# A change to a kernel

A Trainium2 kernel in raw Bass. Each change is traced through the code before it is run; then its result is given, and at the end why.

## The inputs

From the reference program:

~~~python
D_MODEL = 1024
BATCH = 1
SEQ = 256
DEPTH = 1
MEM_LEN = 256
EPS = 1e-6
S5_WIDTH = 512
S5_GROUP = 16
S5_GROUPS = S5_WIDTH // S5_GROUP
S5_STATE = 64
SGU_WIDTH = 1024
SGU_HEADS = 8
SGU_HEAD_DIM = SGU_WIDTH // SGU_HEADS
CHUNK = 128
XATTN_HEADS = 4
XATTN_HEAD_DIM = D_MODEL // XATTN_HEADS
D_FF = ((8 * D_MODEL // 3 + 255) // 256) * 256
OFF_U = S5_WIDTH
OFF_V = OFF_U + SGU_WIDTH
OFF_GA = OFF_V + SGU_WIDTH
OFF_GB = OFF_GA + D_MODEL
IN_COLS = OFF_GB + D_MODEL
DEPTH_2 = 2
HEAD_DIM = 64
NA_HEADS = 8
NA_WIDTH = NA_HEADS * HEAD_DIM
GRID_W = 64
NA_KH_MAX = 8
NA_KW = 16
NA_QCOLS = 16
NA_KCOLS = NA_QCOLS + NA_KW
SW_HEADS = 8
SW_KV_HEADS = 2
SW_GROUP = SW_HEADS // SW_KV_HEADS
SW_WIDTH = SW_HEADS * HEAD_DIM
SW_KV_WIDTH = SW_KV_HEADS * HEAD_DIM
SW_WINDOW = 128
SW_BLOCK = 128
ROT_DIM = HEAD_DIM // 4
ROPE_THETA = 500000.0
OFF_QNA = NA_WIDTH
OFF_KNA = 2 * NA_WIDTH
OFF_VNA = 3 * NA_WIDTH
OFF_QSW = OFF_VNA + SW_WIDTH
OFF_KSW = OFF_QSW + SW_KV_WIDTH
def setup_inputs(seed=0):
    out = dict(first_inputs(seed))
    for name, value in second_inputs(seed + 1).items():
        if name != "x":
            out[name + "_2"] = value
    return out
def setup_inputs(seed=0):
    import zlib
    import numpy as np
    out = dict(_drawn_inputs(seed))
    spreads = {}
    factors = {'mix_norm_g': 4.813,
     's5_lam_re': 64.0,
     's5_lam_im': 25.248,
     's5_log_step': 28.939,
     's5_b_re': 40.496,
     's5_b_im': 40.928,
     's5_c_re': 40.96,
     's5_c_im': 40.208,
     'sgu_ln_g': 8.0,
     'sgu_ln_b': 8.0,
     'sgu_bias': 7.67,
     'xattn_norm_g': 8.0,
     'mem_norm_g': 8.0,
     'ffn_norm_g': 4.039,
     'final_norm_g': 2.759,
     'emb_ln_g_2': 2.87,
     'emb_ln_b_2': 2.811,
     'b_gate_2': 8.0,
     'na_rpb_2': 8.0,
     'sw_sink_2': 8.0,
     'w_branch_na_2': 3.361,
     'w_branch_sw_2': 4.879,
     'w_out_2': 2.759}
    for name, (base, spread) in spreads.items():
        noise = np.random.default_rng([zlib.crc32(name.encode()), seed]).standard_normal(out[name].shape)
        drawn = base * np.exp(spread * noise) if base else spread * noise
        out[name] = __import__('jax').numpy.asarray(drawn.astype(out[name].dtype))
    for name, factor in factors.items():
        out[name] = (out[name] * factor).astype(out[name].dtype)
    return out
~~~

## The kernel

This version passes the check below. Parts that the changes do not touch are left out, as marked.

~~~python
from contextlib import ExitStack
import numpy as np
import concourse.bass as bass
from concourse import mybir
P = 128
TOK = 256
TB = TOK // P
D = 1024
KD = D // P
SLOTS = 7
CHUNK_F = 2048
BANKS = 8
BF = 512
ALU = mybir.AluOpType
ACT = mybir.ActivationFunctionType
F32 = mybir.dt.float32
I32 = mybir.dt.int32
AX_X = mybir.AxisListType.X
S5_G, S5_P, S5_C = 32, 64, 16
PAIRS = S5_G // 2
BLK = 2 * PAIRS
FF_STEPS = 2816 // 256
MOE_E = 8
MOE_PER = 3584 // 256
MOE_STEPS = MOE_E * MOE_PER
ALPHA = 4.0 ** 0.25
EPS = 1e-6
LN_EPS = 1e-5
XSCALE = 256.0 ** -0.5
HSCALE = 64.0 ** -0.5
NORMS = ("x", "mem", "zv", "xattn", "ffn", "final", "emb", "ln1_0", "ln2_0", "ln1_1", "ln2_1")
def ffn_chunks(name, steps):
    out = [("k8", name + "_gate", 0), ("k8", name + "_up", 0)]
    for s in range(1, steps):
        out += [("k8", name + "_gate", s), ("k8", name + "_up", s), ("k2", name + "_down", s - 1)]
    return out + [("k2", name + "_down", steps - 1)]
def plan_chunks():
    c = [("k8", "w_in", i) for i in range(18)]
    c += [("k8", "w_k", i) for i in range(4)] + [("k8", "w_v", i) for i in range(4)]
    c += [("k8", "w_proj_b", i) for i in range(4)]
    c += [("k4", "s5_w_glu", 0)] + [("k4", "w_proj_a", i) for i in range(2)]
    c += [("k8", w, i) for w in ("w_out", "w_q", "w_xo") for i in range(4)]
    c += ffn_chunks("ffn", FF_STEPS)
    for layer in range(2):
        c += [("k8", f"w_in_{layer}", i) for i in range(17)]
        c += [("k4", f"w_na_{layer}", i) for i in range(2)] + [("k4", f"w_sw_{layer}", i) for i in range(2)]
        c += [("k8", f"w_out_{layer}", i) for i in range(4)]
        c += ffn_chunks("dense", FF_STEPS) if layer == 0 else ffn_chunks("moe", MOE_STEPS)
    return c
def plan_units():
    u = []
    def add(name, n):
        u.extend((name, i) for i in range(n))
    add("t_x", 4)
    add("t_mem", 4)
    add("xa", 2)
    add("zv", 4)
    add("t_b", 4)
    add("bu", BLK)
    add("zu", 4)
    add("ga", 4)
    add("gb", 4)
    add("k", 4)
    add("v", 4)
    add("sgu", 4)
    add("pb", 4)
    add("y", 4)
    add("glu", 2)
    add("pa", 4)
    add("out", 4)
    add("t_xattn", 4)
    add("q", 4)
    attention_units(u, "x", 4)
    add("xo", 4)
    add("t_ffn", 4)
    for m in range(2):
        add(f"t_in{m}", 4)
        add(f"projb{m}", 5)
        add(f"qk{m}", 4)
        add(f"ga{m}", 4)
        add(f"t_sw{m}", 3)
        add(f"gb{m}", 4)
        attention_units(u, f"na{m}", 8)
        attention_units(u, f"sw{m}", 8)
        add(f"bna{m}", 4)
        add(f"bsw{m}", 4)
        add(f"out{m}", 4)
        add(f"t_mid{m}", 4)
    add("router", 1)
    add("cb", 4)
    return u
def attention_units(u, name, heads):
    for i in range(heads + 2):
        if i < heads:
            u.append((name + "_s", i))
        if 0 <= i - 1 < heads:
            u.append((name + "_t", i - 1))
        if 0 <= i - 2 < heads:
            u.append((name + "_o", i - 2))
CHUNKS = plan_chunks()
CHUNK_AT = {c: n for n, c in enumerate(CHUNKS)}
UNITS = plan_units()
UNIT_AT = {u: n for n, u in enumerate(UNITS)}
assert len(CHUNKS) % SLOTS == 0 and len(CHUNK_AT) == len(CHUNKS) and len(UNIT_AT) == len(UNITS)
def build(nc, a, out, stop=None):
    with ExitStack() as ctx:
        def sb(name, shape, dt=F32):
            return ctx.enter_context(nc.sbuf_tensor(name, shape, dt))
        def sem(name):
            return ctx.enter_context(nc.semaphore(name))
        ring = sb("ring", [P, SLOTS, CHUNK_F])
        big = sb("big", [P, 16384])
# ... lines 113 to 117 left out
        r_ga = sb("r_ga", [P, 2048])
        r_gb = sb("r_gb", [P, 2048])
        r_k = sb("r_k", [P, 2048])
        r_v = sb("r_v", [P, 2048])
        uT = sb("uT", [P, 4, TOK])
        sguT = sb("sguT", [P, 8, P])
        ident = sb("ident", [P, P])
# ... lines 125 to 139 left out
        rsum = sb("rsum", [P, 2, TB])
        esink = sb("esink", [P, 2, TB])
        rt = sb("rt", [P, 12, TB, 8])
        ones = sb("ones", [P, P])
        psum = ctx.enter_context(nc.psum_tensor("psum", [P, BANKS, BF], F32))
        def view(region, lo, size, pat, **kw):
            return region[:, lo:lo + size].rearrange(pat, **kw)
# ... lines 147 to 163 left out
        v_t = view(r_v, 0, 2048, "p (b d) -> p b d", b=TB)
        ygT = memT[:, 0:4, :]
        yaT = memT[:, 4:8, :]
        sbias = sb("sbias", [1, 8 * P])
        prob = view(r_zv, 0, 1024, "p (n b m) -> p n b m", n=2, b=TB)
        probT = view(r_zv, 1024, 1024, "p (n b l) -> p n b l", n=2, b=TB)
        logit = uT[:, :, :].rearrange("p a t -> p (a t)").rearrange("p (n b m) -> p n b m", n=2, b=TB)
        qT = zuT
        oT = xT
        silu = view(r_zu, 0, 1024, "p (n m) -> p n m", n=2)
        hT = view(r_zu, 1024, 1024, "p (n j t) -> p n j t", n=2, j=2)
        comb = view(r_ga, 0, 2048, "p (e t) -> p e t", e=MOE_E)
        cdiag = view(r_v, 0, 2048, "p (n m) -> p n m", m=P)
        nabias = [view(big, 4096 * m, 4096, "p (h b m) -> p h b m", h=8, b=TB) for m in range(2)]
        bc = view(big, 8192, 7168, "p (n d) -> p n d", d=D)
        swmask = big[:, 15360:15872].rearrange("p (b m) -> p b m", b=TB)
        rope = big[:, 15872:15904].rearrange("p (b c f) -> p b c f", b=TB, c=2)
        wr = big[:, 15904:15968].rearrange("p (k e) -> p k e", e=8)
        qk_t = view(r_gb, 0, 1536, "p (b d) -> p b d", b=TB)
        rtmp = view(r_zv, 0, 2048, "p (n b m) -> p n b m", n=8, b=TB)
        qnT = view(r_zu, 0, 1024, "p (k t) -> p k t", t=TOK)
        knT = view(r_zu, 1024, 1024, "p (k t) -> p k t", t=TOK)
# ... lines 186 to 191 left out
        slot_full = [sem(f"slot_full{i}") for i in range(SLOTS)]
        chunk_used = sem("chunk_used")
        bank_full = [sem(f"bank_full{i}") for i in range(BANKS)]
        bank_free = [sem(f"bank_free{i}") for i in range(BANKS)]
        loads = {n: sem("ld_" + n) for n in (
            "x", "mem", "ident", "gains", "prm", "b", "lnv", "sgu", "sbias", "s5d", "cw", "bgate", "sink",
            "nab", "bc0", "bcn", "consts")}
# ... lines 199 to 216 left out
        g_full = sem("gate_full")
        u_full = sem("up_full")
        silu_ready = sem("silu_ready")
        hT_ready = sem("hT_ready")
        moe_scaled = sem("moe_scaled")
        down_done = sem("down_done")
        acc_free = sem("acc_free")
        qk_roped = sem("qk_roped")
        rexp_in = sem("rexp_in")
        rexp_out = sem("rexp_out")
        diag_ready = sem("diag_ready")
        ones_ready = sem("ones_ready")
        out_ready = sem("out_ready")
        stored = sem("stored")
        def bank(u):
            return psum[:, UNIT_AT[u] % BANKS, :]
        def open_unit(pe, u):
            n = UNIT_AT[u]
            if n >= BANKS:
                pe.wait_ge(bank_free[n % BANKS], n // BANKS)
        def close_unit(last, u):
            last.then_inc(bank_full[UNIT_AT[u] % BANKS], 1)
        def take_unit(eng, u):
            n = UNIT_AT[u]
            eng.wait_ge(bank_full[n % BANKS], n // BANKS + 1)
        def free_unit(last, u):
            last.then_inc(bank_free[UNIT_AT[u] % BANKS], 1)
        def evacuated(eng, u):
            n = UNIT_AT[u]
            eng.wait_ge(bank_free[n % BANKS], n // BANKS + 1)
        def halves(ap):
            return ap.rearrange("p (b c) -> p b c", b=2)
# ... lines 249 to 256 left out
        def sink_col(m, i):
            head = i // 2 + 4 * (i % 2)
            return sink[:, m, head:head + 1]
        block = ctx.enter_context(nc.Block())
        @block.sync
        def _(sp):
            for j in range(SLOTS):
                sp.dma_start(ring[:, j, :], a["stream"][j, :, :]).then_inc(slot_full[j], 16)
            with sp.Fori(1, len(CHUNKS) // SLOTS) as r:
                for j in range(SLOTS):
                    sp.wait_ge(chunk_used, r * SLOTS - SLOTS + j + 1)
                    sp.dma_start(ring[:, j, :], a["stream"][bass.ds(r * SLOTS + j, 1), :, :]
                                 .rearrange("a p f -> (a p) f")).then_inc(slot_full[j], 16)
        @block.gpsimd
        def _(pool):
            for q in range(4):
                take_unit(pool, ("y", q))
            for m in range(2):
                pool.dma_start(nabias[m], a["na_bias"][m]).then_inc(loads["nab"], 16)
            for n in range(7):
                pool.dma_start(bc[:, n, :], a["bc"][n:n + 1, :].to_broadcast([P, D])).then_inc(loads["bc0"], 16)
            pool.dma_start(swmask, a["sw_mask"]).then_inc(loads["consts"], 16)
            pool.dma_start(rope, a["rope"]).then_inc(loads["consts"], 16)
            pool.dma_start(wr, a["router"]).then_inc(loads["consts"], 16)
            for n in range(4):
                pool.wait_ge(xn_ready, 5 + n // 2)
                pool.dma_start(bc[:, 3 + n, :], a["bc"][7 + n:8 + n, :].to_broadcast([P, D])
                               ).then_inc(loads["bcn"], 16)
        @block.tensor
        def _(pe):
            def weights(c):
                n = CHUNK_AT[c]
                pe.wait_ge(slot_full[n % SLOTS], 16 * (n // SLOTS + 1))
                k = {"k8": KD, "k4": 4, "k2": 2}[c[0]]
                return ring[:, n % SLOTS, :].rearrange("p (k c) -> p k c", k=k)
            def release(first, chunk):
                if CHUNK_AT[chunk] > 0:
                    first.then_inc(chunk_used, 1)
# ... lines 295 to 372 left out
            def gate_up(name, s):
                for o, part, full in ((0, "_gate", g_full), (1, "_up", u_full)):
                    product_gu(2 * (s % 2) + o, weights(("k8", name + part, s)), full)
            def product_gu(b, w, full):
                for j in range(2):
                    for k in range(KD):
                        last = nc.tensor.matmul(psum[:, b, j * TOK:(j + 1) * TOK], w[:, k, j * P:(j + 1) * P],
                                                xT[:, k, :], start=(k == 0), stop=(k == KD - 1))
                        if j == k == 0:
                            last.then_inc(chunk_used, 1)
                last.then_inc(full, 1)
            def down(s, w, first, final):
                for k in range(2):
                    for b in range(TB):
                        for c in range(2):
                            last = nc.tensor.matmul(psum[:, 4 + 2 * b + c, :], hT[:, s % 2, k, b * P:(b + 1) * P],
                                                    w[:, k, c * 512:(c + 1) * 512],
                                                    start=(first and k == 0), stop=(final and k == 1),
                                                    skip_group_check=True)
                            if k == b == c == 0:
                                last.then_inc(chunk_used, 1)
                last.then_inc(down_done, 1)
            def all_banks_free(next_unit):
                n = next_unit
                for b in range(BANKS):
                    used = (n - b + BANKS - 1) // BANKS
                    if used > 0:
                        pe.wait_ge(bank_free[b], used)
            def ffn(name, steps, next_unit):
                f0 = ff0[name]
                all_banks_free(next_unit)
                for s in range(steps + 1):
                    if s < steps:
                        if s >= 2:
                            pe.wait_ge(hT_ready, f0 + s - 1)
                        gate_up(name, s)
                    if s >= 1:
                        pe.wait_ge(hT_ready, f0 + s)
                        down(s - 1, weights(("k2", name + "_down", s - 1)), s == 1, s == steps)
# ... lines 412 to 548 left out
                evacuated(pe, (f"t_mid{m}", 3))
                if m == 0:
                    ffn("dense", FF_STEPS, UNIT_AT[("t_in1", 0)])
            pe.wait_ge(loads["consts"], 48)
            open_unit(pe, ("router", 0))
            for b in range(TB):
                for k in range(KD):
                    last = nc.tensor.matmul(bank(("router", 0))[:, b * 8:(b + 1) * 8], xT[:, k, b * P:(b + 1) * P],
                                            wr[:, k, :], start=(k == 0), stop=(k == KD - 1))
            close_unit(last, ("router", 0))
            pe.wait_ge(diag_ready, 1)
            for u in range(4):
                open_unit(pe, ("cb", u))
                for n in range(4):
                    last = nc.tensor.matmul(bank(("cb", u))[:, n * P:(n + 1) * P], ones[:, :],
                                            cdiag[:, 4 * u + n, :], start=True, stop=True)
                close_unit(last, ("cb", u))
            all_banks_free(len(UNITS))
            f0 = ff0["moe"]
            c0 = CHUNK_AT[("k8", "moe_gate", 0)]
            assert c0 % SLOTS == 0
            gate_up("moe", 0)
            def moe_step(par, n, rnd, hr, first):
                if not first:
                    pe.wait_ge(hT_ready, hr - 1)
                for o, full in ((0, g_full), (1, u_full)):
                    pe.wait_ge(slot_full[(n + o) % SLOTS], rnd(n + o))
                    product_gu(2 * par + o, ring[:, (n + o) % SLOTS, :].rearrange("p (k c) -> p k c", k=KD), full)
                pe.wait_ge(hT_ready, hr)
                pe.wait_ge(slot_full[(n + 2) % SLOTS], rnd(n + 2))
                down(1 - par, ring[:, (n + 2) % SLOTS, :].rearrange("p (k c) -> p k c", k=2), first, False)
            r0 = c0 // SLOTS
            moe_step(1, 2, lambda n: 16 * (r0 + n // SLOTS + 1), f0 + 1, True)
            turns = (MOE_STEPS - 2) // 14
            with pe.Fori(0, turns) as t:
                for i in range(14):
                    moe_step(i % 2, 5 + 3 * i, lambda n: t * (16 * 6) + 16 * (r0 + n // SLOTS + 1),
                             t * 14 + (f0 + 2 + i), False)
            for s in range(2 + 14 * turns, MOE_STEPS):
                moe_step(s % 2, 3 * s - 1, lambda n: 16 * (r0 + n // SLOTS + 1), f0 + s, False)
            pe.wait_ge(hT_ready, f0 + MOE_STEPS)
            down(MOE_STEPS - 1, weights(("k2", "moe_down", MOE_STEPS - 1)), False, True)
        @block.scalar
        def _(act):
            def load(dst, src, name):
                act.dma_start(dst, src).then_inc(loads[name], 16)
# ... lines 595 to 599 left out
            load(b_raw, a["s5_b"], "b")
            load(ln_v, a["sgu_ln"].rearrange("(o a) d -> o a d", o=1).to_broadcast([P, 2, D]), "lnv")
            load(sguT[:, :, :], a["sgu_w"], "sgu")
            load(sbias[:, :], a["sgu_bias"], "sbias")
            load(s5d[:, :], a["s5_d"], "s5d")
            load(bgate[:, :, :], a["b_gate"], "bgate")
            load(sink[:, :, :], a["sink"].rearrange("(o a) d -> o a d", o=1).to_broadcast([P, 2, 8]), "sink")
            stds = [0]
            def std():
                stds[0] += 1
                act.wait_ge(var_ready, stds[0])
                nc.scalar.activation(sd[:, :], ve[:, :], ACT.Sqrt).then_inc(std_ready, 1)
# ... lines 612 to 623 left out
            def out_of(u, dst, func):
                take_unit(act, u)
                free_unit(nc.scalar.activation(dst, halves(bank(u)), func), u)
# ... lines 627 to 692 left out
                out_of(("k", i), kT[:, 2 * i:2 * i + 2, :], ACT.Copy)
            for i in range(4):
                out_of(("v", i), v_t[:, :, i * 256:(i + 1) * 256], ACT.Copy)
            for q in range(4):
                evacuated(act, ("y", q))
                nc.scalar.activation(ygT[:, q, :], ygT[:, q, :], ACT.Gelu_apprx_tanh).then_inc(yg_ready, 1)
            for i in range(2):
# ... lines 700 to 753 left out
                    std()
            act.wait_ge(rexp_in, 1)
            nc.scalar.activation(rt[:, 8, :, 0], rt[:, 7, :, 0], ACT.Exp).then_inc(rexp_out, 1)
            for u in range(4):
                out_of(("cb", u), comb[:, 2 * u:2 * u + 2, :], ACT.Copy)
            f0 = ff0["moe"]
            for s in range(2):
                act.wait_ge(g_full, f0 + s + 1)
                nc.scalar.activation(silu[:, s, :], psum[:, 2 * s, :], ACT.Silu).then_inc(silu_ready, 1)
            with act.Fori(1, MOE_STEPS // 2) as t:
                for s in range(2):
                    act.wait_ge(g_full, t * 2 + (f0 + s + 1))
                    act.wait_ge(hT_ready, t * 2 + (f0 + s - 1))
                    nc.scalar.activation(silu[:, s, :], psum[:, 2 * s, :], ACT.Silu).then_inc(silu_ready, 1)
            std()
            act.wait_ge(out_ready, 1)
            act.dma_start(out.rearrange("a (b p) d -> p (a b) d", p=P), h[:, :, :]).then_inc(stored, 16)
            act.wait_ge(stored, 16)
        @block.vector
        def _(dve):
            V = nc.vector
            steps = [0]
            def link(ins):
                steps[0] += 1
                ins.then_inc(dve_step, 1)
                dve.wait_ge(dve_step, steps[0])
# ... lines 780 to 797 left out
            def scaled(dst, src, ready):
                for b in range(TB):
                    last = V.tensor_scalar(dst[:, b, :], src[:, b, :], rstd[:, b:b + 1], None, ALU.mult)
                last.then_inc(ready, 1)
            def layer_norm(x, g, b_, eps):
                stats(x, False, eps)
                for b in range(TB):
                    last = V.tensor_scalar(x[:, b, :], x[:, b, :], mv[:, b, 0:1], rstd[:, b:b + 1],
                                           ALU.subtract, ALU.mult)
                link(last)
                for b in range(TB):
                    last = V.tensor_tensor(x[:, b, :], x[:, b, :], g, ALU.mult)
                link(last)
                for b in range(TB):
                    last = V.tensor_tensor(x[:, b, :], x[:, b, :], b_, ALU.add)
                return last
# ... lines 814 to 862 left out
                    V.tensor_tensor(hT[:, s % 2, :, :], halves(silu[:, s % 2, :]), halves(psum[:, 2 * (s % 2) + 1, :]),
                                    ALU.mult).then_inc(hT_ready, 1)
            def add_sums(n, alpha=None):
                dve.wait_ge(down_done, (FF_STEPS, 2 * FF_STEPS, 2 * FF_STEPS + MOE_STEPS)[n - 1])
                for b in range(TB):
                    for c in range(2):
                        hs = h[:, b, c * 512:(c + 1) * 512]
                        acc = psum[:, 4 + 2 * b + c, :]
                        if alpha is None:
                            last = V.tensor_tensor(hs, hs, acc, ALU.add)
                        else:
                            last = V.scalar_tensor_tensor(hs, hs, alpha, acc, ALU.mult, ALU.add)
                last.then_inc(acc_free, 1)
                dve.wait_ge(acc_free, n)
# ... lines 877 to 884 left out
            LR, LI, LS, STEP, X, KF, R, H, KI, ER = range(10)
            ANG, KA, MAG, NR, ARE, AIM, CRE, CIM, T1, T2 = 12, 10, 11, 13, 14, 15, 16, 17, 18, 19
            SN, SH = 20, 21
# ... lines 888 to 970 left out
                    def at(o):
                        return states[:, bass.ds(t * per + (j + o), 1), :, :].rearrange("p a r k -> p (a r) k")
# ... lines 973 to 1034 left out
            layer_norm(h, bc[:, 1, :], bc[:, 2, :], LN_EPS).then_inc(xn_ready, 1)
            dve.wait_ge(xn_ready, 4)
            dve.wait_ge(loads["nab"], 32)
            dve.wait_ge(loads["consts"], 48)
            dve.wait_ge(loads["sink"], 16)
            for m in range(2):
                evacuated(dve, (f"projb{m}", 4))
# ... lines 1042 to 1103 left out
            link(V.tensor_scalar(den, ex, 1.0, None, ALU.add))
            link(V.reciprocal(w1, den))
            link(V.tensor_tensor(w2, ex, w1, ALU.mult))
            V.tensor_tensor(f1, f1, w1.to_broadcast([P, TB, 8]), ALU.mult)
            link(V.tensor_tensor(f2, f2, w2.to_broadcast([P, TB, 8]), ALU.mult))
            link(V.tensor_tensor(f1, f1, f2, ALU.add))
            for e in range(MOE_E):
                for b in range(TB):
                    last = V.tensor_scalar(cdiag[:, 2 * e + b, :], ident[:, :], f1[:, b, e:e + 1], None, ALU.mult)
            last.then_inc(diag_ready, 1)
            f0 = ff0["moe"]
            evacuated(dve, ("cb", 3))
            def moe_mul(s, n, e_comb, first):
                dve.wait_ge(silu_ready, n + 1)
                sl = halves(silu[:, s % 2, :])
                V.tensor_tensor(sl, sl, e_comb, ALU.mult).then_inc(moe_scaled, 1)
                dve.wait_ge(u_full, n + 1)
                if not first:
                    dve.wait_ge(down_done, n - 1)
                dve.wait_ge(moe_scaled, n - f0 + 1)
                V.tensor_tensor(hT[:, s % 2, :, :], sl, halves(psum[:, 2 * (s % 2) + 1, :]),
                                ALU.mult).then_inc(hT_ready, 1)
            with dve.Fori(0, MOE_E) as e:
                for s in range(MOE_PER):
                    cb = comb[:, bass.ds(e, 1), :].to_broadcast([P, 2, TOK])
                    moe_mul(s, e * MOE_PER + (f0 + s), cb, False)
            add_sums(3, ALPHA)
            last = layer_norm(h, bc[:, 5, :], bc[:, 6, :], LN_EPS)
            last.then_inc(out_ready, 1)
def weight_stream(w):
    out = np.empty((len(CHUNKS), P, CHUNK_F), np.float32)
    for n, (kind, name, i) in enumerate(CHUNKS):
        m = w[name]
        if m.ndim == 3:
            per = MOE_PER
            m, i = m[i // per], i % per
        if kind == "k2":
            out[n] = m[256 * i:256 * i + 256].reshape(2, P, D).transpose(1, 0, 2).reshape(P, CHUNK_F)
        else:
            k, cols = (KD, 256) if kind == "k8" else (4, 512)
            part = m[:, cols * i:cols * (i + 1)]
            out[n] = part.reshape(k, P, cols).transpose(1, 0, 2).reshape(P, CHUNK_F)
    return out
def pair_heads():
    return np.concatenate([np.arange(64) + 64 * hd for i in range(4) for hd in (i, i + 4)])
def na_bias_layout(rpb):
    q, k = np.arange(TOK)[:, None], np.arange(TOK)[None, :]
    qr, qc, kr, kc = q // 64, q % 64, k // 64, k % 64
    start = np.clip(qc - 8, 0, 48)
    valid = (kc >= start) & (kc < start + 16)
    dr, dc = kr - qr + 7, np.clip(kc - qc + 15, 0, 30)
    out = np.where(valid[None], rpb[:, dr, dc], np.float32(-1e30))
    return out.reshape(8, TB, P, TOK).transpose(2, 0, 1, 3)
def layout(i):
# ... lines 1158 to 1173 left out
    def col(v):
        return v.reshape(-1, P).T
    def states(v):
        v = v.reshape(2, PAIRS, 2, S5_P, *v.shape[3:])
        return np.moveaxis(v, (2, 3), (0, 1)).reshape(P, BLK, *v.shape[4:])
# ... lines 1179 to 1184 left out
    pos = np.arange(TOK, dtype=np.float32)
# ... lines 1186 to 1190 left out
    return {
# ... lines 1192 to 1203 left out
        "sink": f["sw_sink_2"],
        "na_bias": np.stack([na_bias_layout(f["na_rpb_2"][m]) for m in range(2)]),
        "sw_mask": band, "rope": rope,
        "router": f["moe_router_2"][0].reshape(KD, P, 8).transpose(1, 0, 2),
        "bc": np.stack([f["final_norm_g"], f["emb_ln_g_2"], f["emb_ln_b_2"]]
                       + [f[n][m] for m in range(2) for n in ("ln1_g_2", "ln1_b_2", "ln2_g_2", "ln2_b_2")]),
    }
def kernel(**inputs):
# ... lines 1212 to 1215 left out
    for name, v in layout(inputs).items():
        arrays["in_" + name] = np.ascontiguousarray(v)
        aps[name] = nc.dram_tensor("in_" + name, v.shape, mybir.dt.from_np(v.dtype), kind="ExternalInput").ap()
    out = nc.dram_tensor("out_dram", (1, TOK, D), F32, kind="ExternalOutput").ap()
# ... lines 1220 to 1223 left out
~~~

## The check

Each version is built for the chip and then run in the instruction-level simulator with its race detector on. The run must end, and the outputs must be finite and agree with the reference within bounds. A version can fail by a data race, a semaphore race, a deadlock, NaN or inf, wrong values, a read of memory that it has not written, or a refusal by the build. The simulator fills memory that was never written with NaN and refuses most reads of bytes that still belong to an earlier tile.

## Change 1, to the kernel above

~~~diff
--- before.py
+++ after.py
@@ -22,7 +22,10 @@
 FF_STEPS = 2816 // 256
 MOE_E = 8
 MOE_PER = 3584 // 256
-MOE_STEPS = MOE_E * MOE_PER
+MOE_CHUNKS = 3 * MOE_PER
+CAP = P
+OVER = (2 * TOK) // (CAP + 1)
+PASSES = MOE_E + OVER + 1
 ALPHA = 4.0 ** 0.25
 EPS = 1e-6
 LN_EPS = 1e-5
@@ -34,6 +37,14 @@
     for s in range(1, steps):
         out += [("k8", name + "_gate", s), ("k8", name + "_up", s), ("k2", name + "_down", s - 1)]
     return out + [("k2", name + "_down", steps - 1)]
+def moe_chunks(e):
+    out = []
+    for s in range(MOE_PER + 2):
+        if s < MOE_PER:
+            out += [("k8", "moe_gate", e * MOE_PER + s), ("k8", "moe_up", e * MOE_PER + s)]
+        if s >= 2:
+            out.append(("k2", "moe_down", e * MOE_PER + s - 2))
+    return out
 def plan_chunks():
     c = [("k8", "w_in", i) for i in range(18)]
     c += [("k8", "w_k", i) for i in range(4)] + [("k8", "w_v", i) for i in range(4)]
@@ -45,7 +56,10 @@
         c += [("k8", f"w_in_{layer}", i) for i in range(17)]
         c += [("k4", f"w_na_{layer}", i) for i in range(2)] + [("k4", f"w_sw_{layer}", i) for i in range(2)]
         c += [("k8", f"w_out_{layer}", i) for i in range(4)]
-        c += ffn_chunks("dense", FF_STEPS) if layer == 0 else ffn_chunks("moe", MOE_STEPS)
+        if layer == 0:
+            c += ffn_chunks("dense", FF_STEPS)
+    for e in range(MOE_E):
+        c += moe_chunks(e)
     return c
 def plan_units():
     u = []
@@ -87,7 +101,7 @@
         add(f"out{m}", 4)
         add(f"t_mid{m}", 4)
     add("router", 1)
-    add("cb", 4)
+    add("pos", 1)
     return u
 def attention_units(u, name, heads):
     for i in range(heads + 2):
@@ -101,7 +115,8 @@
 CHUNK_AT = {c: n for n, c in enumerate(CHUNKS)}
 UNITS = plan_units()
 UNIT_AT = {u: n for n, u in enumerate(UNITS)}
-assert len(CHUNKS) % SLOTS == 0 and len(CHUNK_AT) == len(CHUNKS) and len(UNIT_AT) == len(UNITS)
+MOE_C0 = CHUNK_AT[("k8", "moe_gate", 0)]
+assert len(CHUNKS) % SLOTS == 0 and MOE_C0 % SLOTS == 0 and MOE_CHUNKS % SLOTS == 0 and len(CHUNK_AT) == len(CHUNKS) and len(UNIT_AT) == len(UNITS)
 def build(nc, a, out, stop=None):
     with ExitStack() as ctx:
         def sb(name, shape, dt=F32):
@@ -140,6 +155,7 @@
         rsum = sb("rsum", [P, 2, TB])
         esink = sb("esink", [P, 2, TB])
         rt = sb("rt", [P, 12, TB, 8])
+        mask = rt[:, 11, :, :]
         ones = sb("ones", [P, P])
         psum = ctx.enter_context(nc.psum_tensor("psum", [P, BANKS, BF], F32))
         def view(region, lo, size, pat, **kw):
@@ -164,7 +180,7 @@
         v_t = view(r_v, 0, 2048, "p (b d) -> p b d", b=TB)
         ygT = memT[:, 0:4, :]
         yaT = memT[:, 4:8, :]
-        sbias = sb("sbias", [1, 8 * P])
+        sbias = yaT.rearrange("p a t -> p (a t)")
         prob = view(r_zv, 0, 1024, "p (n b m) -> p n b m", n=2, b=TB)
         probT = view(r_zv, 1024, 1024, "p (n b l) -> p n b l", n=2, b=TB)
         logit = uT[:, :, :].rearrange("p a t -> p (a t)").rearrange("p (n b m) -> p n b m", n=2, b=TB)
@@ -172,13 +188,25 @@
         oT = xT
         silu = view(r_zu, 0, 1024, "p (n m) -> p n m", n=2)
         hT = view(r_zu, 1024, 1024, "p (n j t) -> p n j t", n=2, j=2)
-        comb = view(r_ga, 0, 2048, "p (e t) -> p e t", e=MOE_E)
-        cdiag = view(r_v, 0, 2048, "p (n m) -> p n m", m=P)
+        xe = view(r_ga, 0, 1024, "p (k m) -> p k m", k=KD)
+        o_e = view(r_ga, 1024, 1024, "p (c d) -> p c d", c=2)
+        pick = view(r_gb, 0, 256, "p (b m) -> p b m", b=TB)
+        pickT = view(r_gb, 256, 256, "p (b m) -> p b m", b=TB)
+        e_silu = view(r_gb, 512, 512, "p (n m) -> p n m", n=2)
+        e_h = view(r_gb, 1024, 512, "p (n m) -> p n m", n=2)
+        e_hT = view(r_gb, 1536, 512, "p (n k m) -> p n k m", n=2, k=2)
+        ysum = view(r_v, 0, 2048, "p (b d) -> p b d", b=TB)
+        pass_pos = sb("pass_pos", [P, TB, PASSES])
+        pass_w = sb("pass_w", [P, TB, PASSES])
+        over = sb("over", [P, 4, PASSES - MOE_E, 8])
+        table = sb("table", [P, 8], I32)
         nabias = [view(big, 4096 * m, 4096, "p (h b m) -> p h b m", h=8, b=TB) for m in range(2)]
         bc = view(big, 8192, 7168, "p (n d) -> p n d", d=D)
         swmask = big[:, 15360:15872].rearrange("p (b m) -> p b m", b=TB)
         rope = big[:, 15872:15904].rearrange("p (b c f) -> p b c f", b=TB, c=2)
         wr = big[:, 15904:15968].rearrange("p (k e) -> p k e", e=8)
+        before = big[:, 15968:16096]
+        iota = big[:, 16096:16224]
         qk_t = view(r_gb, 0, 1536, "p (b d) -> p b d", b=TB)
         rtmp = view(r_zv, 0, 2048, "p (n b m) -> p n b m", n=8, b=TB)
         qnT = view(r_zu, 0, 1024, "p (k t) -> p k t", t=TOK)
@@ -218,13 +246,26 @@
         u_full = sem("up_full")
         silu_ready = sem("silu_ready")
         hT_ready = sem("hT_ready")
-        moe_scaled = sem("moe_scaled")
         down_done = sem("down_done")
         acc_free = sem("acc_free")
         qk_roped = sem("qk_roped")
         rexp_in = sem("rexp_in")
         rexp_out = sem("rexp_out")
-        diag_ready = sem("diag_ready")
+        mask_ready = sem("mask_ready")
+        table_ready = sem("table_ready")
+        pick_ready = sem("pick_ready")
+        gathered = sem("gathered")
+        xe_act = sem("xe_act")
+        xe_dve = sem("xe_dve")
+        hT_full = sem("hT_full")
+        hT_moved = sem("hT_moved")
+        oe_full = sem("oe_full")
+        oe_act = sem("oe_act")
+        oe_dve = sem("oe_dve")
+        pickT_full = sem("pickT_full")
+        pickT_ready = sem("pickT_ready")
+        scattered = sem("scattered")
+        y_added = sem("y_added")
         ones_ready = sem("ones_ready")
         out_ready = sem("out_ready")
         stored = sem("stored")
@@ -267,6 +308,16 @@
                     sp.wait_ge(chunk_used, r * SLOTS - SLOTS + j + 1)
                     sp.dma_start(ring[:, j, :], a["stream"][bass.ds(r * SLOTS + j, 1), :, :]
                                  .rearrange("a p f -> (a p) f")).then_inc(slot_full[j], 16)
+            sp.wait_ge(table_ready, 1)
+            n_over = sp.value_load(table[0:1, 1:2], min_val=0, max_val=OVER)
+            with sp.If(n_over > 0):
+                with sp.Fori(0, n_over) as p:
+                    e = sp.value_load(table[0:1, bass.ds(p + 2, 1)], min_val=0, max_val=MOE_E - 1)
+                    with sp.Fori(0, MOE_CHUNKS // SLOTS) as r:
+                        for j in range(SLOTS):
+                            sp.wait_ge(chunk_used, p * MOE_CHUNKS + r * SLOTS + (len(CHUNKS) - SLOTS + j + 1))
+                            sp.dma_start(ring[:, j, :], a["stream"][bass.ds(e * MOE_CHUNKS + r * SLOTS + (MOE_C0 + j), 1), :, :]
+                                         .rearrange("a p f -> (a p) f")).then_inc(slot_full[j], 16)
         @block.gpsimd
         def _(pool):
             for q in range(4):
@@ -278,6 +329,8 @@
             pool.dma_start(swmask, a["sw_mask"]).then_inc(loads["consts"], 16)
             pool.dma_start(rope, a["rope"]).then_inc(loads["consts"], 16)
             pool.dma_start(wr, a["router"]).then_inc(loads["consts"], 16)
+            pool.dma_start(before, a["before"]).then_inc(loads["consts"], 16)
+            pool.dma_start(iota, a["iota"]).then_inc(loads["consts"], 16)
             for n in range(4):
                 pool.wait_ge(xn_ready, 5 + n // 2)
                 pool.dma_start(bc[:, 3 + n, :], a["bc"][7 + n:8 + n, :].to_broadcast([P, D])
@@ -549,45 +602,102 @@
                 evacuated(pe, (f"t_mid{m}", 3))
                 if m == 0:
                     ffn("dense", FF_STEPS, UNIT_AT[("t_in1", 0)])
-            pe.wait_ge(loads["consts"], 48)
+            pe.wait_ge(loads["consts"], 80)
             open_unit(pe, ("router", 0))
             for b in range(TB):
                 for k in range(KD):
                     last = nc.tensor.matmul(bank(("router", 0))[:, b * 8:(b + 1) * 8], xT[:, k, b * P:(b + 1) * P],
                                             wr[:, k, :], start=(k == 0), stop=(k == KD - 1))
             close_unit(last, ("router", 0))
-            pe.wait_ge(diag_ready, 1)
-            for u in range(4):
-                open_unit(pe, ("cb", u))
-                for n in range(4):
-                    last = nc.tensor.matmul(bank(("cb", u))[:, n * P:(n + 1) * P], ones[:, :],
-                                            cdiag[:, 4 * u + n, :], start=True, stop=True)
-                close_unit(last, ("cb", u))
+            pe.wait_ge(mask_ready, 1)
+            open_unit(pe, ("pos", 0))
+            pos = bank(("pos", 0))
+            nc.tensor.matmul(pos[:, 0:8], before, mask[:, 0, :], start=True, stop=True)
+            nc.tensor.matmul(pos[:, 8:16], ones[:, :], mask[:, 0, :], start=True, stop=False)
+            nc.tensor.matmul(pos[:, 8:16], before, mask[:, 1, :], start=False, stop=True)
+            nc.tensor.matmul(pos[:, 16:24], ones[:, :], mask[:, 0, :], start=True, stop=False)
+            close_unit(nc.tensor.matmul(pos[:, 16:24], ones[:, :], mask[:, 1, :], start=False, stop=True),
+                       ("pos", 0))
             all_banks_free(len(UNITS))
+            def gather():
+                for k in range(KD):
+                    for b in range(TB):
+                        last = nc.tensor.matmul(psum[:, 6 + k // 4, (k % 4) * P:(k % 4 + 1) * P],
+                                                h[:, b, k * P:(k + 1) * P], pick[:, b, :],
+                                                start=(b == 0), stop=(b == TB - 1))
+                last.then_inc(gathered, 1)
+            def transpose_pick():
+                for b in range(TB):
+                    last = nc.tensor.transpose(psum[:, 3, b * P:(b + 1) * P], pick[:, b, :], ident[:, :])
+                last.then_inc(pickT_full, 1)
+            pe.wait_ge(pick_ready, 1)
+            gather()
+            transpose_pick()
             f0 = ff0["moe"]
-            c0 = CHUNK_AT[("k8", "moe_gate", 0)]
-            assert c0 % SLOTS == 0
-            gate_up("moe", 0)
-            def moe_step(par, n, rnd, hr, first):
-                if not first:
-                    pe.wait_ge(hT_ready, hr - 1)
-                for o, full in ((0, g_full), (1, u_full)):
-                    pe.wait_ge(slot_full[(n + o) % SLOTS], rnd(n + o))
-                    product_gu(2 * par + o, ring[:, (n + o) % SLOTS, :].rearrange("p (k c) -> p k c", k=KD), full)
-                pe.wait_ge(hT_ready, hr)
-                pe.wait_ge(slot_full[(n + 2) % SLOTS], rnd(n + 2))
-                down(1 - par, ring[:, (n + 2) % SLOTS, :].rearrange("p (k c) -> p k c", k=2), first, False)
-            r0 = c0 // SLOTS
-            moe_step(1, 2, lambda n: 16 * (r0 + n // SLOTS + 1), f0 + 1, True)
-            turns = (MOE_STEPS - 2) // 14
-            with pe.Fori(0, turns) as t:
-                for i in range(14):
-                    moe_step(i % 2, 5 + 3 * i, lambda n: t * (16 * 6) + 16 * (r0 + n // SLOTS + 1),
-                             t * 14 + (f0 + 2 + i), False)
-            for s in range(2 + 14 * turns, MOE_STEPS):
-                moe_step(s % 2, 3 * s - 1, lambda n: 16 * (r0 + n // SLOTS + 1), f0 + s, False)
-            pe.wait_ge(hT_ready, f0 + MOE_STEPS)
-            down(MOE_STEPS - 1, weights(("k2", "moe_down", MOE_STEPS - 1)), False, True)
+            pe.wait_ge(table_ready, 1)
+            n_pass = pe.value_load(table[0:1, 0:1], min_val=MOE_E, max_val=MOE_E + OVER)
+            with pe.Fori(0, n_pass) as p:
+                chunk = [0]
+                def next_chunk(k):
+                    n = chunk[0]
+                    chunk[0] += 1
+                    pe.wait_ge(slot_full[n % SLOTS], p * (16 * MOE_CHUNKS // SLOTS)
+                               + 16 * (MOE_C0 // SLOTS + n // SLOTS + 1))
+                    return ring[:, n % SLOTS, :].rearrange("p (k c) -> p k c", k=k)
+                def half_product(s, o, full):
+                    w = next_chunk(KD)
+                    for k in range(KD):
+                        last = nc.tensor.matmul(psum[:, s % 2, o * 256:(o + 1) * 256], xe[:, k, :], w[:, k, :],
+                                                start=(k == 0), stop=(k == KD - 1))
+                        if k == 0:
+                            last.then_inc(chunk_used, 1)
+                    last.then_inc(full, 1)
+                def transpose_h(s):
+                    pe.wait_ge(hT_ready, p * MOE_PER + (f0 + s + 1))
+                    for k in range(2):
+                        last = nc.tensor.transpose(psum[:, 2, (2 * (s % 2) + k) * P:(2 * (s % 2) + k + 1) * P],
+                                                   e_h[:, s % 2, k * P:(k + 1) * P], ident[:, :])
+                    last.then_inc(hT_full, 1)
+                def expert_down(s):
+                    pe.wait_ge(hT_moved, p * MOE_PER + (s + 1))
+                    w = next_chunk(2)
+                    for k in range(2):
+                        for c in range(2):
+                            last = nc.tensor.matmul(psum[:, 4 + c, :], e_hT[:, s % 2, k, :],
+                                                    w[:, k, c * 512:(c + 1) * 512],
+                                                    start=(s == 0 and k == 0), stop=(s == MOE_PER - 1 and k == 1),
+                                                    skip_group_check=True)
+                            if k == c == 0:
+                                last.then_inc(chunk_used, 1)
+                    if s == MOE_PER - 1:
+                        last.then_inc(oe_full, 1)
+                pe.wait_ge(xe_act, p + 1)
+                pe.wait_ge(xe_dve, p + 1)
+                for s in range(MOE_PER):
+                    if s < 2:
+                        pe.wait_ge(y_added, p * 4 + (s + 1))
+                    pe.wait_ge(hT_ready, p * MOE_PER + (f0 + s - 1))
+                    half_product(s, 0, g_full)
+                    half_product(s, 1, u_full)
+                    if s >= 1:
+                        transpose_h(s - 1)
+                    if s == 2:
+                        pe.wait_ge(y_added, p * 4 + 4)
+                    if s >= 2:
+                        expert_down(s - 2)
+                expert_down(MOE_PER - 2)
+                transpose_h(MOE_PER - 1)
+                pe.wait_ge(pick_ready, p + 2)
+                gather()
+                expert_down(MOE_PER - 1)
+                transpose_pick()
+                pe.wait_ge(oe_act, p + 1)
+                pe.wait_ge(oe_dve, p + 1)
+                pe.wait_ge(pickT_ready, p + 1)
+                for b in range(TB):
+                    for c in range(2):
+                        nc.tensor.matmul(psum[:, 4 * b + c, :], pickT[:, b, :], o_e[:, c, :],
+                                         start=True, stop=True).then_inc(scattered, 1)
         @block.scalar
         def _(act):
             def load(dst, src, name):
@@ -600,7 +710,6 @@
             load(b_raw, a["s5_b"], "b")
             load(ln_v, a["sgu_ln"].rearrange("(o a) d -> o a d", o=1).to_broadcast([P, 2, D]), "lnv")
             load(sguT[:, :, :], a["sgu_w"], "sgu")
-            load(sbias[:, :], a["sgu_bias"], "sbias")
             load(s5d[:, :], a["s5_d"], "s5d")
             load(bgate[:, :, :], a["b_gate"], "bgate")
             load(sink[:, :, :], a["sink"].rearrange("(o a) d -> o a d", o=1).to_broadcast([P, 2, 8]), "sink")
@@ -693,6 +802,7 @@
                 out_of(("k", i), kT[:, 2 * i:2 * i + 2, :], ACT.Copy)
             for i in range(4):
                 out_of(("v", i), v_t[:, :, i * 256:(i + 1) * 256], ACT.Copy)
+            act.dma_start(sbias[0:1, :], a["sgu_bias"]).then_inc(loads["sbias"], 16)
             for q in range(4):
                 evacuated(act, ("y", q))
                 nc.scalar.activation(ygT[:, q, :], ygT[:, q, :], ACT.Gelu_apprx_tanh).then_inc(yg_ready, 1)
@@ -754,20 +864,37 @@
                     std()
             act.wait_ge(rexp_in, 1)
             nc.scalar.activation(rt[:, 8, :, 0], rt[:, 7, :, 0], ACT.Exp).then_inc(rexp_out, 1)
-            for u in range(4):
-                out_of(("cb", u), comb[:, 2 * u:2 * u + 2, :], ACT.Copy)
             f0 = ff0["moe"]
-            for s in range(2):
-                act.wait_ge(g_full, f0 + s + 1)
-                nc.scalar.activation(silu[:, s, :], psum[:, 2 * s, :], ACT.Silu).then_inc(silu_ready, 1)
-            with act.Fori(1, MOE_STEPS // 2) as t:
-                for s in range(2):
-                    act.wait_ge(g_full, t * 2 + (f0 + s + 1))
-                    act.wait_ge(hT_ready, t * 2 + (f0 + s - 1))
-                    nc.scalar.activation(silu[:, s, :], psum[:, 2 * s, :], ACT.Silu).then_inc(silu_ready, 1)
+            def move_xe(n):
+                act.wait_ge(gathered, n)
+                nc.scalar.activation(xe[:, 0:4, :], psum[:, 6, :].rearrange("p (k m) -> p k m", k=4),
+                                     ACT.Copy).then_inc(xe_act, 1)
+            def move_pickT(n):
+                act.wait_ge(pickT_full, n)
+                nc.scalar.activation(pickT, halves(psum[:, 3, 0:TOK]), ACT.Copy).then_inc(pickT_ready, 1)
+            move_xe(1)
+            move_pickT(1)
+            act.wait_ge(table_ready, 1)
+            n_pass = act.value_load(table[0:1, 0:1], min_val=MOE_E, max_val=MOE_E + OVER)
+            with act.Fori(0, n_pass) as p:
+                for s in range(MOE_PER + 1):
+                    if s < MOE_PER:
+                        act.wait_ge(g_full, p * MOE_PER + (f0 + s + 1))
+                        nc.scalar.activation(e_silu[:, s % 2, :], psum[:, s % 2, 0:256], ACT.Silu
+                                             ).then_inc(silu_ready, 1)
+                    if s >= 1:
+                        act.wait_ge(hT_full, p * MOE_PER + s)
+                        nc.scalar.activation(e_hT[:, (s - 1) % 2, :, :],
+                                             halves(psum[:, 2, 256 * ((s - 1) % 2):256 * ((s - 1) % 2) + 256]),
+                                             ACT.Copy).then_inc(hT_moved, 1)
+                move_xe(p + 2)
+                act.wait_ge(oe_full, p + 1)
+                nc.scalar.activation(o_e[:, 0, :], psum[:, 4, :], ACT.Copy).then_inc(oe_act, 1)
+                act.wait_ge(scattered, p * 4 + 4)
+                move_pickT(p + 2)
             std()
             act.wait_ge(out_ready, 1)
-            act.dma_start(out.rearrange("a (b p) d -> p (a b) d", p=P), h[:, :, :]).then_inc(stored, 16)
+            act.dma_start(out.rearrange("a (b p) d -> p (a b) d", p=P), ysum).then_inc(stored, 16)
             act.wait_ge(stored, 16)
         @block.vector
         def _(dve):
@@ -863,7 +990,7 @@
                     V.tensor_tensor(hT[:, s % 2, :, :], halves(silu[:, s % 2, :]), halves(psum[:, 2 * (s % 2) + 1, :]),
                                     ALU.mult).then_inc(hT_ready, 1)
             def add_sums(n, alpha=None):
-                dve.wait_ge(down_done, (FF_STEPS, 2 * FF_STEPS, 2 * FF_STEPS + MOE_STEPS)[n - 1])
+                dve.wait_ge(down_done, FF_STEPS * n)
                 for b in range(TB):
                     for c in range(2):
                         hs = h[:, b, c * 512:(c + 1) * 512]
@@ -1035,7 +1162,7 @@
             layer_norm(h, bc[:, 1, :], bc[:, 2, :], LN_EPS).then_inc(xn_ready, 1)
             dve.wait_ge(xn_ready, 4)
             dve.wait_ge(loads["nab"], 32)
-            dve.wait_ge(loads["consts"], 48)
+            dve.wait_ge(loads["consts"], 80)
             dve.wait_ge(loads["sink"], 16)
             for m in range(2):
                 evacuated(dve, (f"projb{m}", 4))
@@ -1104,32 +1231,76 @@
             link(V.tensor_scalar(den, ex, 1.0, None, ALU.add))
             link(V.reciprocal(w1, den))
             link(V.tensor_tensor(w2, ex, w1, ALU.mult))
+            V.tensor_tensor(mask, f1, f2, ALU.add).then_inc(mask_ready, 1)
             V.tensor_tensor(f1, f1, w1.to_broadcast([P, TB, 8]), ALU.mult)
             link(V.tensor_tensor(f2, f2, w2.to_broadcast([P, TB, 8]), ALU.mult))
-            link(V.tensor_tensor(f1, f1, f2, ALU.add))
-            for e in range(MOE_E):
+            link(V.tensor_tensor(pass_w[:, :, 0:8], f1, f2, ALU.add))
+            take_unit(dve, ("pos", 0))
+            pos = bank(("pos", 0))
+            V.scalar_tensor_tensor(l2, pos[:, 0:16].rearrange("p (b e) -> p b e", e=8), 1.0, mask, ALU.add, ALU.mult)
+            last = V.tensor_copy(m2[:, 0, :], pos[:, 16:24])
+            free_unit(last, ("pos", 0))
+            evacuated(dve, ("pos", 0))
+            V.tensor_scalar(pass_pos[:, :, 0:8], l2, -1.0, None, ALU.add)
+            link(V.tensor_scalar(m2[:, 0, :], m2[:, 0, :], float(CAP), None, ALU.is_gt))
+            link(V.tensor_tensor_scan(m2[:, 1, :], ones[:, 0:8], m2[:, 0, :], 0.0, ALU.mult, ALU.add))
+            n_x = PASSES - MOE_E
+            sel, prod = over[:, 0, :, :], over[:, 1, :, :]
+            for j in range(n_x):
+                last = V.scalar_tensor_tensor(sel[:, j, :], m2[:, 1, :], float(j + 1), m2[:, 0, :],
+                                              ALU.is_equal, ALU.mult)
+            link(last)
+            link(V.tensor_scalar(c1_, l2, -float(CAP), None, ALU.add))
+            red = over[:, 3, 0, 0:n_x]
+            for b in range(TB):
+                link(V.tensor_tensor(prod, sel, c1_[:, b, :].unsqueeze(1).to_broadcast([P, n_x, 8]), ALU.mult))
+                link(V.tensor_reduce(red, prod, AX_X, ALU.add))
+                link(V.tensor_scalar(pass_pos[:, b, MOE_E:], red, -1.0, None, ALU.add))
+                link(V.tensor_tensor(prod, sel, pass_w[:, b, 0:8].unsqueeze(1).to_broadcast([P, n_x, 8]), ALU.mult))
+                link(V.tensor_reduce(pass_w[:, b, MOE_E:], prod, AX_X, ALU.add))
+            link(V.tensor_tensor(prod, sel, iota[:, 0:8].unsqueeze(1).to_broadcast([P, n_x, 8]), ALU.mult))
+            link(V.tensor_reduce(red, prod, AX_X, ALU.add))
+            V.tensor_copy(table[:, 2:2 + n_x], red)
+            V.tensor_scalar(table[:, 0:1], m2[:, 1, 7:8], float(MOE_E), None, ALU.add)
+            V.tensor_copy(table[:, 1:2], m2[:, 1, 7:8]).then_inc(table_ready, 1)
+            def build_pick(n, col):
                 for b in range(TB):
-                    last = V.tensor_scalar(cdiag[:, 2 * e + b, :], ident[:, :], f1[:, b, e:e + 1], None, ALU.mult)
-            last.then_inc(diag_ready, 1)
+                    last = V.tensor_scalar(pick[:, b, :], iota, col(b), None, ALU.is_equal)
+                last.then_inc(pick_ready, 1)
+            def move_xe(n):
+                dve.wait_ge(gathered, n)
+                V.tensor_copy(xe[:, 4:8, :], psum[:, 7, :].rearrange("p (k m) -> p k m", k=4)).then_inc(xe_dve, 1)
+            build_pick(0, lambda b: pass_pos[:, b, 0:1])
+            for b in range(TB):
+                for c in range(2):
+                    V.tensor_scalar(ysum[:, b, c * 512:(c + 1) * 512], h[:, b, c * 512:(c + 1) * 512], ALPHA, None,
+                                    ALU.mult).then_inc(y_added, 1)
+            move_xe(1)
             f0 = ff0["moe"]
-            evacuated(dve, ("cb", 3))
-            def moe_mul(s, n, e_comb, first):
-                dve.wait_ge(silu_ready, n + 1)
-                sl = halves(silu[:, s % 2, :])
-                V.tensor_tensor(sl, sl, e_comb, ALU.mult).then_inc(moe_scaled, 1)
-                dve.wait_ge(u_full, n + 1)
-                if not first:
-                    dve.wait_ge(down_done, n - 1)
-                dve.wait_ge(moe_scaled, n - f0 + 1)
-                V.tensor_tensor(hT[:, s % 2, :, :], sl, halves(psum[:, 2 * (s % 2) + 1, :]),
-                                ALU.mult).then_inc(hT_ready, 1)
-            with dve.Fori(0, MOE_E) as e:
+            dve.wait_ge(table_ready, 1)
+            n_pass = dve.value_load(table[0:1, 0:1], min_val=MOE_E, max_val=MOE_E + OVER)
+            with dve.Fori(0, n_pass) as p:
                 for s in range(MOE_PER):
-                    cb = comb[:, bass.ds(e, 1), :].to_broadcast([P, 2, TOK])
-                    moe_mul(s, e * MOE_PER + (f0 + s), cb, False)
-            add_sums(3, ALPHA)
-            last = layer_norm(h, bc[:, 5, :], bc[:, 6, :], LN_EPS)
-            last.then_inc(out_ready, 1)
+                    dve.wait_ge(silu_ready, p * MOE_PER + (f0 + s + 1))
+                    dve.wait_ge(u_full, p * MOE_PER + (f0 + s + 1))
+                    V.tensor_tensor(e_h[:, s % 2, :], e_silu[:, s % 2, :], psum[:, s % 2, 256:512],
+                                    ALU.mult).then_inc(hT_ready, 1)
+                    if s == 2:
+                        dve.wait_ge(gathered, p + 1)
+                        dve.wait_ge(pickT_full, p + 1)
+                        build_pick(p, lambda b: pass_pos[:, b, bass.ds(p + 1, 1)])
+                move_xe(p + 2)
+                dve.wait_ge(oe_full, p + 1)
+                V.tensor_copy(o_e[:, 1, :], psum[:, 5, :]).then_inc(oe_dve, 1)
+                for b in range(TB):
+                    for c in range(2):
+                        dve.wait_ge(scattered, p * 4 + (2 * b + c + 1))
+                        ys = ysum[:, b, c * 512:(c + 1) * 512]
+                        V.scalar_tensor_tensor(ys, psum[:, 4 * b + c, :], pass_w[:, b, bass.ds(p, 1)], ys,
+                                               ALU.mult, ALU.add).then_inc(y_added, 1)
+            dve.wait_ge(loads["bcn"], 16 * 4)
+            dve.wait_ge(y_added, n_pass * 4 + 4)
+            layer_norm(ysum, bc[:, 5, :], bc[:, 6, :], LN_EPS).then_inc(out_ready, 1)
 def weight_stream(w):
     out = np.empty((len(CHUNKS), P, CHUNK_F), np.float32)
     for n, (kind, name, i) in enumerate(CHUNKS):
@@ -1204,6 +1375,8 @@
         "sink": f["sw_sink_2"],
         "na_bias": np.stack([na_bias_layout(f["na_rpb_2"][m]) for m in range(2)]),
         "sw_mask": band, "rope": rope,
+        "before": np.triu(np.ones((P, P), np.float32), 1),
+        "iota": np.broadcast_to(np.arange(P, dtype=np.float32), (P, P)),
         "router": f["moe_router_2"][0].reshape(KD, P, 8).transpose(1, 0, 2),
         "bc": np.stack([f["final_norm_g"], f["emb_ln_g_2"], f["emb_ln_b_2"]]
                        + [f[n][m] for m in range(2) for n in ("ln1_g_2", "ln1_b_2", "ln2_g_2", "ln2_b_2")]),
~~~

### Trace

1. The hunks, in order.
 - Constants: `MOE_CHUNKS` = 42, `CAP` = 128, `OVER` = 512 // 129 = 3, `PASSES` = 12.
 - `moe_chunks` and `plan_chunks`: per-expert chunk order. `plan_units`: `cb` (4) becomes `pos` (1).
 - SBUF: `mask` = `rt` slot 11; `sbias` moves onto `yaT`; new views of `r_ga`, `r_gb`, `r_v`; new `pass_pos`, `pass_w`, `over`, `table`; `before` and `iota` in `big`.
 - Semaphores: `moe_scaled` and `diag_ready` go; fifteen are added.
 - SP: overflow loads. Pool: two more constant DMAs.
 - PE: position counts, gather, and a pass loop over banks 0 to 7.
 - ACT: later `sbias` load, new moves, output taken from `ysum`.
 - DVE: routing, `build_pick`, weighted sum, final norm on `ysum`. Host: `before`, `iota`.

2. Chunk order. `moe_chunks` gives g0 u0 g1 u1 g2 u2 d0 … g13 u13 d11 d12 d13. PE takes two chunks per s, then `expert_down(s - 2)`, then downs 12 and 13. The orders agree. The expert chunks begin at 161 = 23·7, 42 = 6·7, and the total is 161 + 336 = 497 = 71·7. The wait is `p * 96 + 16 * (23 + n // 7 + 1)`, and each slot gains 6·16 = 96 per pass.

3. Overflow loads. Chunk N = 497 + 42p + 7r + j replaces N − 7, which is finished once `chunk_used` reaches N − 6. SP waits for `p*42 + r*7 + 491 + j`, the same number. For j = 6 at the start this is 497, reached by the first matmul of chunk 497, already loaded at j = 0. No cycle forms. At most three experts can exceed 128 of 512 assignments, and none exceeds 256, so one extra pass each suffices.

4. Routing. `before[j, i]` = 1 for j < i, so the matmul counts earlier tokens; block 1 adds block 0's totals through `ones`. The three column groups in the bank run one after another, so a later start destroys no open sum. `l2` becomes (pos+1)·mask, and `pass_pos` is pos or −1. The scan counts overfull experts, and `sel` picks the j-th. An overflow column becomes pos − 128 for a selected token, −129 for another, or −1 when unused. Positions outside 0..127 match no `iota` entry. `table` columns 2 to 5 fit eight. The largest `p + 1` is 11, inside 12. The earlier definitions of `l2`, `m2` and `c1_` are left out.

5. New constants and moved storage. Five DMAs give 80, and both printed waits say 80. `big` ends at 16224 of 16384. Could the `sbias` DMA overwrite `memT` while PE reads it? ACT has taken the last `v` unit by then, so those matmuls are complete. The PE wait for `loads["sbias"]` is left out. Space falls: 4096 bytes of `sbias` go, and 96 + 96 + 512 + 32 bytes arrive.

6. Orientation. `gather` uses `h` (token, d) with `pick` (token, slot), giving `xe` (d, slot). `half_product` gives (slot, 256); `transpose_h` gives (ff, slot); `expert_down` gives (slot, 512). The scatter contracts `pickT` (slot, token) with `o_e`. Unfilled slots are zero and add nothing. `pass_w` then weights each token.

7. Buffer reuse by bytes. `half_product(s)` waits for `hT_ready >= p*14 + f0 + s - 1`, so DVE has finished step s − 2 before bank s % 2 is rewritten; this also protects `e_silu`. `e_h` is rewritten after `u_full(s)`, which follows `transpose_h(s - 2)` on PE. `e_hT` for s − 1 follows `hT_full`, whose transpose comes after `expert_down(s - 3)`. `y_added` starts with 4; at p = 1, s = 0 the wait is 5, meaning bank 0 was emptied; s = 1 waits 6, and s = 2 waits 8 before banks 4 and 5.

8. End of a pass. `pick` is rebuilt at s = 2 after `gathered` and `pickT_full` reach p + 1, and PE waits for `pick_ready >= p + 2`. `transpose_pick` overwrites bank 3 before waiting for `pickT_ready`. Is the preceding ACT read done? That move precedes all the pass's ACT work in a strict FIFO, and `expert_down` has waited for this pass's `hT_moved`; it is done. `move_pickT(p + 2)` waits for all four scatters. At p = 10 the extra gather reads zeros in `pick`.

9. Reuse at bank granularity. Step 7 compared bytes only. The removed `product_gu` for MoE put gate in bank 2·par and up in 2·par + 1. The new line writes `psum[:, s % 2, o * 256:(o + 1) * 256]`, so gate and up share a bank. `half_product(s, 0, g_full)` raises `g_full` on its last matmul, and PE goes directly to `half_product(s, 1, u_full)`.

 At p = 0, s = 0, f0 = 22: `g_full` reaches 23, and ACT passes `act.wait_ge(g_full, p * MOE_PER + (f0 + s + 1))`. It reads `psum[:, 0, 0:256]`. PE now writes eight matmuls into `psum[:, 0, 256:512]`, waiting only for the up chunk's `slot_full`. Does any line make ACT wait for `u_full`, or PE for `silu_ready`? None of the printed loops does; only DVE waits for `u_full`.

 Both cover all 128 partitions of one bank. The Trainium skill's PSUM page says that a TensorE write and a ScalarE read on one bank and quadrant collide even at disjoint columns: the hardware does not stall, it raises an error, and readers mostly get wrong data. It says to guard by bank and quadrant, not by address. The pair is unordered in all 14 steps of every pass.

10. A second instance. ACT iteration s does silu(s), then moves half (s − 1) % 2 of bank 2. `transpose_h(s)` writes the other half of bank 2 after `hT_ready` for s, which follows silu(s) but not the move of s − 1. `expert_down(s - 1)`, which waits for that move, comes after the transpose. That is another unordered same-bank pair. Bank 6 (ACT) and 7 (DVE) for `xe`, and 4 and 5 for `o_e`, are separate and clean.

11. Final norm. DVE waits for `y_added` at `n_pass * 4 + 4`, and for `bcn` at 64. Sums between passes are ordered through PE's `y_added` wait and the later `u_full`. ACT calls `std()` after its loop and sends `ysum` after `out_ready`. `stats` is left out.

12. Weighing. Counts, shapes, routing and byte reuse close. The first fault met is the shared gate/up bank at p = 0, s = 0: ACT reads while PE may write, with nothing between them; bank 2 follows as a second. The residual doubt is whether the race detector judges PSUM by bank or by bytes, since the bytes are disjoint. The forecast is a PSUM bank conflict.

Verdict before the run: it fails with a data race (chance of passing: 40 in 100).

### Result

The version failed with a data race.

~~~text
PsumBankConflict: PSUM bank conflict (core 0): Activation READ(psum) and the earlier PE WRITE(psum) both use PSUM bank 0, partitions 0-31, and nothing orders them: the earlier instruction is PE instruction #3083 and engine Activation is only synchronized with PE instructions through #3075.
Prior Instruction I-4040 :  PE Matmult out=[dt.float32@psum_set+256:[[4096, 128], [1, 256]]] in=[dt.float32@ring_set+3840:[[14336, 128], [1, 256]], dt.float32@r_ga_set+896:[[2048, 128], [1, 128]]] start_tensor_calc=False stop_tensor_calc=True tile_size=(128, 128) tile_position=(0, 0)  update:S[up_full]++1
Current Instruction I-5221 : ACT Activation wait:S[gate_full]>=R[Activation_tmp_5218] out=[dt.float32@r_gb_set+512:[[2048, 128], [1, 256]]] in=[dt.float32@psum_set:[[4096, 128], [1, 256]], 0, 1, 0] func=ActivationFunctionType.Silu  update:S[silu_ready]++1
~~~

## Trying a fix

Step 9: the Activation read of bank 0 on `gate_full` is ordered through PE #3075, not `up_full` matmul #3083. ACT must wait for `u_full`, preserving the layout. Step 10's bank 2 slip needs `transpose_h(s)` to wait for `hT_moved` of s − 1.

~~~diff
--- before.py
+++ after.py
@@ -655,4 +655,5 @@
                 def transpose_h(s):
                     pe.wait_ge(hT_ready, p * MOE_PER + (f0 + s + 1))
+                    pe.wait_ge(hT_moved, p * MOE_PER + s)
                     for k in range(2):
                         last = nc.tensor.transpose(psum[:, 2, (2 * (s % 2) + k) * P:(2 * (s % 2) + k + 1) * P],
@@ -880,5 +881,5 @@
                 for s in range(MOE_PER + 1):
                     if s < MOE_PER:
-                        act.wait_ge(g_full, p * MOE_PER + (f0 + s + 1))
+                        act.wait_ge(u_full, p * MOE_PER + (f0 + s + 1))
                         nc.scalar.activation(e_silu[:, s % 2, :], psum[:, s % 2, 0:256], ACT.Silu
                                              ).then_inc(silu_ready, 1)
~~~

`u_full` follows both halves on PE, and DVE still reads after `silu_ready`. Move s − 1 needs only `transpose_h(s - 1)` and silu(s), both possible before PE reaches `transpose_h(s)`, so the new wait closes no cycle; at s = 0 it names the previous pass. No storage is added. A later fault in the overflow path, the final norm or left-out lines may still be hidden, but the printed waits favour a pass. Chance of passing: 77 in 100.

The patched version passed the check.

The run confirms that the two waits together clear the check; neither hunk was tested alone, and the patched version was not run on a chip. Both add real order. They give up the overlap of silu(s) with the up half, and of `transpose_h(s)` with the previous move. "At s = 0 it names the previous pass" fails for p = 0, where the wait is for 0. "ACT must wait for `u_full`" is too strong: with the same layout, holding the up matmuls until `silu_ready` covers step s would order the pair too. The MoE increments of `g_full` now have no waiter.

## Why change 1 failed

Two engines' accesses to one PSUM bank and quadrant need an order even when their columns are disjoint; that is the rule of the Trainium skill's PSUM page. Before the change, `product_gu(2 * par + o, ...)` gave gate and up separate banks, which made the early `g_full` wait sound.

On a chip. The failing version would be harmed: the skill page reports `PSUM_COLLISION` and mostly wrong read data when a TensorE write overlaps a ScalarE read in one bank and quadrant. It was not run on a chip.

The trace in hindsight. Step 9 decided it, with the reported pair and the right rule. One overreach is in step 10: "`expert_down(s - 1)`, which waits for that move, comes after the transpose" is true for s = 1 to 12. For s = 13, `expert_down(MOE_PER - 2)` stands before `transpose_h(MOE_PER - 1)`, so that pair is ordered.

For s = 1 to 12 the bank 2 fault is real by the code, though no message names it. The patched version closes it with the wait for `hT_moved` in `transpose_h`, which adds nothing at s = 0 and s = 13.

The first result settles step 12's doubt: between two engines the detector judges PSUM by bank and partitions, not bytes. Steps 4, 5 and 11 leave parts open on left-out lines, and f0 = 22 in step 9 rests on a left-out definition of `ff0`.

To carry over. When a change packs two matmul results into one PSUM bank, check that every access by another engine is ordered against every matmul that writes the same bank and quadrant, not just against the one that wrote its columns. Either side may do the waiting.
